# A change to a kernel

A Trainium2 kernel in Tile for eight cores. Each change is traced through the code before it is run; then its result is given, and at the end why.

## The inputs

From the reference program:

~~~python
D_MODEL = 1024
BATCH = 1
SEQ = 1024
DEPTH = 1
CHUNK = 64
D_MIX = D_MODEL
POOL_W = D_MIX // 2
POOL_WINDOWS = (2, 4, 8, 16)
N_POOL = len(POOL_WINDOWS)
POOL_GROUP = POOL_W // N_POOL
ATT_W = D_MIX - POOL_W
N_HEADS = 8
HEAD_DIM = ATT_W // N_HEADS
LEFT_CHUNKS = 8
BAND = (LEFT_CHUNKS + 1) * CHUNK
MAX_REL = 128
N_REL = 2 * MAX_REL + 1
D_FF = 2816
CONV_K = 3
PLE_DIM = 256
IN_COLS = POOL_W + 3 * ATT_W
EPS = 1e-6
kernel_name = "hybrid_pool_chunkattn_convffn_ple"
_drawn_inputs = setup_float32
def setup_float32(seed: int = 0) -> dict:
    key = jax.random.key(0)
    ks = jax.random.split(key, 20)
    f32 = jnp.float32
    nrm = lambda k, shape, s: (jax.random.normal(k, shape, f32) * s).astype(f32)
    return {
        "x": nrm(ks[0], (BATCH, SEQ, D_MODEL), 1.0),
        "p": nrm(ks[1], (DEPTH, BATCH, SEQ, PLE_DIM), 1.0),
        "norm_mix_g": 1.0 + nrm(ks[2], (DEPTH, D_MODEL), 0.02),
        "w_in": nrm(ks[3], (DEPTH, D_MODEL, IN_COLS), D_MODEL ** -0.5),
        "pool_w": nrm(ks[4], (DEPTH, N_POOL, POOL_GROUP, POOL_GROUP), POOL_GROUP ** -0.5),
        "pool_b": nrm(ks[5], (DEPTH, POOL_W), 0.01),
        "pool_scale": 1.0 + nrm(ks[6], (DEPTH, POOL_W), 0.1),
        "rel_bias": nrm(ks[7], (DEPTH, N_HEADS, N_REL), 0.5),
        "w_out": nrm(ks[8], (DEPTH, D_MIX, D_MODEL), 0.5 * D_MIX ** -0.5),
        "norm_ffn_g": 1.0 + nrm(ks[9], (DEPTH, D_MODEL), 0.02),
        "w_up": nrm(ks[10], (DEPTH, D_MODEL, 2 * D_FF), D_MODEL ** -0.5),
        "conv_w": nrm(ks[11], (DEPTH, CONV_K, D_FF), CONV_K ** -0.5),
        "conv_b": nrm(ks[12], (DEPTH, D_FF), 0.01),
        "w_down": nrm(ks[13], (DEPTH, D_FF, D_MODEL), 0.5 * D_FF ** -0.5),
        "norm_ple_g": 1.0 + nrm(ks[14], (DEPTH, D_MODEL), 0.02),
        "w_ple_gate": nrm(ks[15], (DEPTH, D_MODEL, D_MODEL), D_MODEL ** -0.5),
        "b_ple_gate": nrm(ks[16], (DEPTH, D_MODEL), 0.01),
        "w_ple": nrm(ks[17], (DEPTH, PLE_DIM, D_MODEL), 0.5 * PLE_DIM ** -0.5),
        "final_g": 1.0 + nrm(ks[18], (D_MODEL,), 0.02),
    }
def setup_float32(seed=0):
    import zlib
    import numpy as np
    out = dict(_drawn_inputs(seed))
    spreads = {}
    factors = {'norm_mix_g': 8.0,
     'pool_b': 42.288,
     'rel_bias': 3.711,
     'norm_ffn_g': 6.795,
     'conv_b': 39.396,
     'norm_ple_g': 64.0,
     'b_ple_gate': 64.0,
     'final_g': 8.423,
     'p': 2.801,
     'w_ple_gate': 4.211,
     'w_ple': 2.81}
    for name, (base, spread) in spreads.items():
        noise = np.random.default_rng([zlib.crc32(name.encode()), seed]).standard_normal(out[name].shape)
        drawn = base * np.exp(spread * noise) if base else spread * noise
        out[name] = __import__('jax').numpy.asarray(drawn.astype(out[name].dtype))
    for name, factor in factors.items():
        out[name] = (out[name] * factor).astype(out[name].dtype)
    return out
def setup_inputs():
    return {k: jnp.asarray(v).astype(jnp.bfloat16) for k, v in setup_float32(0).items()}
~~~

## The kernel

This version passes the check below.

~~~python
import numpy as np
import ml_dtypes
import concourse.bass as bass
import concourse.tile as tile
from concourse import mybir
from concourse.replica_groups import get_cc_xor_peer_info
BF = mybir.dt.bfloat16
FP = mybir.dt.float16
F32 = mybir.dt.float32
I32 = mybir.dt.int32
ACT = mybir.ActivationFunctionType
ALU = mybir.AluOpType
AX = mybir.AxisListType
EPS = 1e-6
SYNC = mybir.DependencyInfo(mybir.DependencyClass.Sync, mybir.DependencyReason.DATA)
NEG = -1e30
WINDOWS = (2, 4, 8, 16)
def input_shard_spec():
    c8 = ("core_a", "core_b", "hbm")
    return {
        "rel_bias": (None, c8, None),
        "conv_w": (None, None, c8),
        "conv_b": (None, c8),
    }
def _pool_tables():
    tab = np.zeros((8, 128, 3, 128), np.float32)
    tp = np.arange(128)[:, None]
    t = np.arange(128)[None, :]
    for r in range(8):
        win = WINDOWS[r // 2]
        inside = (tp <= t) & (tp > t - win)
        eye = (tp == t).astype(np.float32)
        tab[r, :, 0] = inside / win - eye
        tab[r, :, 1] = ((tp - 128) > t - win) / win
        tab[r, :, 2] = inside / np.minimum(t + 1, win) - eye
    return tab.reshape(8, 128, 384).astype(ml_dtypes.bfloat16)
def _consts():
    c = np.zeros((128, 3, 128), np.float32)
    c[:, 0] = np.eye(128)
    c[:, 1] = np.eye(128)[::-1]
    c[:, 2] = 1.0
    return c.reshape(128, 384).astype(ml_dtypes.bfloat16)
def _aug():
    a = np.zeros((4, 1024), np.float32)
    half = (np.arange(1024) % 128) >= 64
    a[0] = 1.0
    a[1] = np.where(half, -60000.0, 0.0)
    a[2] = 1.0
    a[3] = np.where(half, 0.0, 60000.0)
    return a.astype(np.float16)
def kernel(tc, ins, outs):
    nc = tc.nc
    out = outs[0]
    tab_d = nc.inline_tensor(_pool_tables(), name="pool_tab")
    const_d = nc.inline_tensor(_consts(), name="const_tab")
    aug_d = nc.inline_tensor(_aug(), name="aug_tab")
    ext_d = nc.dram_tensor("ext_bias", [1, 512], BF)
    pid = nc.sync.partition_id()
    me = bass.ds(pid, 1)
    pid2 = nc.scalar.partition_id()
    DMA = nc.sync.dma_start
    DMA2 = nc.scalar.dma_start
    DMA3 = nc.gpsimd.dma_start
    with (
        tc.sbuf_pool(name="sb", bufs=1) as sb,
        tc.sbuf_pool(name="w2", bufs=2) as w2,
        tc.psum_pool(name="pp", bufs=1) as pp,
    ):
        n_ps = [0]
        def ps(shape, dt=F32):
            n_ps[0] += 1
            return pp.tile(shape, dt, name=f"ps{n_ps[0]}", tag="ps", bufs=4)
        def psS(shape, dt=F32):
            n_ps[0] += 1
            return pp.tile(shape, dt, name=f"psS{n_ps[0]}", tag="S", bufs=2)
        big = sb.tile([128, 8192], BF, name="big")
        bigv = big[:].rearrange("p (h k r i) -> p h k r i", h=2, r=8, k=8)
        xs = sb.tile([128, 2, 8, 64], BF, name="xs")
        rB = sb.tile([128, 2, 8, 64], F32, name="rB")
        r2B = sb.tile([128, 8, 64], F32, name="r2B")
        rs_own = sb.tile([128, 2, 64], F32, name="rs_own")
        msend = [sb.tile([128, 8, 64], BF, name=f"msend{h}") for h in range(2)]
        mrecv = [sb.tile([128, 8, 64], BF, name=f"mrecv{h}") for h in range(2)]
        hn = [sb.tile([128, 8, 64], BF, name=f"hn{h}") for h in range(2)]
        gsend = [[sb.tile([128, 8, 64], BF, name=f"gsend{h}{j}") for j in range(3)] for h in range(2)]
        grecv = [[sb.tile([128, 8, 64], BF, name=f"grecv{h}{j}") for j in range(3)] for h in range(2)]
        Wc = sb.tile([128, 8, 1024], BF, name="Wc")
        FN = (128, 128, 96)
        shared = [big[:], Wc[:], rB[:], r2B[:]] + [m[:] for m in mrecv] + [g[:] for hh in grecv for g in hh]
        with (
            tc.collective(replica_groups=[list(range(8))], shared_outs=shared, sems=26) as cc,
            tc.manual_schedule(),
        ):
            sems = list(cc.sems)
            si = 0
            def after(dma, ins):
                tc.add_manual_dep(dma.ins, ins.ins.name, SYNC, reason="load_order")
                return dma
            def send_all(dst, src, pat):
                nonlocal si
                n = cc.remote_dma_broadcast_einops(dst, src, remote_sem=sems[si], repeat=pat)
                cc.wait_inc(sems[si], n, acquire=[dst])
                si += 1
            def a2a(dst, src):
                nonlocal si
                n = cc.remote_dma_broadcast_einops(dst, src, remote_sem=sems[si], rearrange="R p S i -> S p R i")
                cc.wait_inc(sems[si], n, acquire=[dst])
                si += 1
            def rsqrt(dst, src, x, t):
                nc.vector.tensor_scalar(x, src, 1.0 / 1024, EPS, ALU.mult, ALU.add)
                nc.vector.tensor_scalar(dst.bitcast(I32), x.bitcast(I32), -0.5, float(0x5F3759DF), ALU.mult, ALU.add)
                for _ in range(2):
                    nc.vector.scalar_tensor_tensor(t, dst, -0.5, dst, ALU.mult, ALU.mult)
                    nc.vector.tensor_tensor(t, t, x, ALU.mult)
                    nc.vector.scalar_tensor_tensor(dst, t, 1.5, dst, ALU.add, ALU.mult)
            C3 = 0.375**0.5
            def rsqrt3(dst, src, x, t, between=None):
                nc.vector.tensor_scalar(x, src, 1.0 / 1024, EPS, ALU.mult, ALU.add)
                nc.vector.tensor_scalar(dst.bitcast(I32), x.bitcast(I32), -0.5, float(0x5F3759DF), ALU.mult, ALU.add)
                nc.vector.scalar_tensor_tensor(t, dst, C3, dst, ALU.mult, ALU.mult)
                nc.vector.tensor_tensor(t, t, x, ALU.mult)
                if between is not None:
                    between()
                nc.vector.scalar_tensor_tensor(t, t, -10.0 / 3.0 * C3, t, ALU.add, ALU.mult)
                return nc.vector.scalar_tensor_tensor(dst, t, 1.875, dst, ALU.add, ALU.mult)
            def bc(col, n=64):
                return col.unsqueeze(2).to_broadcast([128, col.shape[-1], n])
            warm = sb.tile([128, 2], F32, name="warm")
            nc.vector.memset(warm[:], 0.0)
            wz = w2.tile([128, 640], BF, name="wz", tag="PT")
            nc.vector.memset(wz[:], 0.0)
            nc.scalar.activation(warm[:, 0:1], warm[:, 1:2], ACT.Exp)
            QT = sb.tile([128, 1024], FP, name="QT")
            KTn = sb.tile([128, 1024], FP, name="KTn")
            KTf = sb.tile([128, 1024], FP, name="KTf", tag="ktf")
            sc = sb.tile([128, 1], BF, name="sc")
            nc.gpsimd.memset(sc[:], 1.0)
            nc.vector.memset(QT[64:128, :], 0.0)
            nc.vector.memset(KTf[64:128, :], 0.0)
            nc.vector.memset(KTn[64:128, :], 0.0)
            def warm_pe(n):
                z = ps([128, 512])
                for _ in range(n):
                    nc.tensor.matmul(z[:], lhsT=wz[:, 0:128], rhs=wz[:, 0:512], start=True, stop=True)
            cst = sb.tile([128, 384], BF, name="cst")
            DMA2(cst[:], const_d[:])
            ident, anti, ones = cst[:, 0:128], cst[:, 128:256], cst[:, 256:384]
            x_own = sb.tile([128, 1024], BF, name="x_own", tag="x_own")
            xv = ins["x"][0].rearrange("(h r t) d -> h r t d", h=2, r=8)
            DMA(x_own[0:64, :], xv[0, me].rearrange("o t d -> (o t) d"))
            DMA2(x_own[64:128, :], xv[1, bass.ds(pid2, 1)].rearrange("o t d -> (o t) d"))
            prm = sb.tile([8, 128], BF, name="prm")
            DMA2(prm[:], ins["norm_mix_g"].rearrange("o (k c) -> (o k) c", c=128))
            prmc = sb.tile([32, 128], BF, name="prmc")
            cvr = sb.tile([4, 352], BF, name="cvr")
            wqk = sb.tile([128, 8, 128], BF, name="wqk", tag="wqk")
            wvu = sb.tile([128, 8, 128], BF, name="wvu")
            wi = ins["w_in"][0].rearrange("(k p) c -> p k c", p=128)
            def load_in(dst, base, eng=DMA, p=pid):
                return eng(dst, wi[:, :, bass.ds(p * 64 + base, 64)])
            load_in(wqk[:, :, 0:64], 512)
            load_in(wqk[:, :, 64:128], 1024)
            wug = sb.tile([128, 8, 128], BF, name="wug")
            pwo = sb.tile([128, 64], BF, name="pwo")
            DMA(wug[:], wi[:, :, bass.ds((pid // 2) * 128, 128)])
            DMA(pwo[:], ins["pool_w"][0, bass.ds(pid // 2, 1), :, bass.ds((pid % 2) * 64, 64)].rearrange("o c d -> (o c) d"))
            DMA2(ext_d[0:1, 0:128], ins["rel_bias"][0, :, 129:257])
            rb = ins["rel_bias"][0, :, 256:257]
            DMA2(ext_d[0:1, 128:256].unsqueeze(2), bass.AP(tensor=rb.tensor, offset=rb.offset, ap=[[1, 1], [0, 128], [1, 1]]))
            wqkf = sb.tile([128, 8, 128], FP, name="wqkf", tag="wqkf")
            wvuf = sb.tile([128, 8, 128], FP, name="wvuf", tag="wvuf")
            ltab = sb.tile([128, 3, 128], BF, name="ltab")
            H = sb.tile([128, 2, 128], BF, name="H")
            rsrc = ins["rel_bias"][0, :, 1:2]
            gts = sb.tile([128, 3, 1032], BF, name="gts")
            DMA3(QT[64:66, :], aug_d[0:2, :])
            DMA3(KTf[64:66, :], aug_d[2:4, :])
            DMA3(sc[64:65, 0:1], ins["rel_bias"][0, :, 256:257])
            nc.gpsimd.memset(gts[:, :, 0:8], 0.0)
            identf = sb.tile([128, 128], F32, name="identf", tag="identf")
            nc.vector.tensor_copy(identf[:], ident)
            warm_pe(8)
            xT = ps([128, 8, 128], BF)
            for k in range(8):
                nc.tensor.transpose(xT[:, k, :], x_own[:, 128 * k : 128 * k + 128], ident)
            sqx = w2.tile([128, 1024], BF, name="sqx", tag="ct")
            ss = sb.tile([128, 2], F32, name="ss")
            nc.scalar.activation(sqx[:, 0:512], x_own[:, 0:512], ACT.Square, accum_out=ss[:, 0:1])
            nc.vector.scalar_tensor_tensor(sqx[:, 512:1024], x_own[:, 512:1024], 1.0, x_own[:, 512:1024], ALU.mult, ALU.mult, accum_out=ss[:, 1:2])
            for q in range(2):
                c = slice(4 * q, 4 * q + 4)
                nc.vector.tensor_copy(xs[:, 0, c], xT[:, c, 0:64])
                send_all(bigv[:, 0, c], xs[:, 0, c], "R p k i -> S p k R i")
            hsrc = ext_d[0:1, 0:256]
            rst1 = sb.tile([128, 1], F32, name="rst1")
            rsx1 = sb.tile([128, 1], F32, name="rsx1")
            rstd1 = sb.tile([128, 1], F32, name="rstd1")
            rstt1 = sb.tile([128, 1], F32, name="rstt1")
            prmT = sb.tile([128, 64], F32, name="prmT")
            gmix = prmT[:, 0:8]
            gffn, gple, gfin = prmT[:, 16:24], prmT[:, 24:32], prmT[:, 32:40]
            tpg = ps([128, 64], BF)
            nc.tensor.transpose(tpg[:, 0:8], prm[:], ident[0:8, 0:8])
            warm_pe(4)
            nc.scalar.copy(prmT[:, 0:8], tpg[:, 0:8])
            for k in range(5):
                nc.scalar.activation(wqkf[:, k, :], wqk[:, k, :], ACT.Copy, scale=gmix[:, k : k + 1])
            nc.vector.tensor_tensor(rst1[:], ss[:, 0:1], ss[:, 1:2], ALU.add)
            rsqrt(rstd1[:], rst1[:], rsx1[:], rstt1[:])
            wuT = sb.tile([128, 8, 128], BF, name="wuT", tag="vu")
            tpu = ps([128, 8, 128], BF)
            for k in range(8):
                nc.tensor.transpose(tpu[:, k, :], wug[:, k, :], ident)
            rsb = sb.tile([128, 128], F32, name="rsb", tag="rsb")
            nc.vector.tensor_copy(rsb[:], rstd1[:].to_broadcast([128, 128]))
            prs = ps([128, 128])
            nc.tensor.transpose(prs[:], rsb[:], identf[:])
            wr = nc.vector.tensor_copy(rs_own[:].rearrange("p h i -> p (h i)"), prs[:])
            nc.vector.tensor_tensor(wqkf[:, 5:8, :], wqk[:, 5:8, :], bc(gmix[:, 5:8], 128), ALU.mult)
            nc.scalar.copy(wuT[:], tpu[:])
            after(load_in(wvu[:, :, 64:128], 1536, DMA2, pid2), wr)
            nc.scalar.copy(xs[:, 1], xT[:, :, 64:128])
            after(DMA(H[:, 0, :], bass.AP(tensor=hsrc.tensor, offset=0, ap=[[1, 128], [1, 128]])), wr)
            DMA(H[:, 1, :], bass.AP(tensor=rsrc.tensor, offset=rsrc.offset, ap=[[1, 128], [1, 128]]))
            send_all(rB[:, 0], rs_own[:, 0], "R p i -> S p R i")
            pwu = ps([128, 8, 64])
            for k in range(8):
                nc.tensor.matmul(pwu[:, k, :], lhsT=wuT[:, k, :], rhs=pwo[:], start=True, stop=True)
            nc.vector.tensor_tensor(wvuf[:, :, 0:64], pwu[:], bc(gmix), ALU.mult)
            send_all(bigv[:, 1], xs[:, 1], "R p k i -> S p k R i")
            send_all(rB[:, 1], rs_own[:, 1], "R p i -> S p R i")
            nc.gpsimd.memset(H[0:64, 1, 0:64], NEG)
            nc.gpsimd.tensor_tensor(wvuf[:, :, 64:128], wvu[:, :, 64:128], bc(gmix), ALU.mult)
            after(DMA(ltab[:].rearrange("p a b -> p (a b)"), tab_d[me].rearrange("o p f -> (o p) f")), wr)
            psb = sb.tile([128, 2], BF, name="psb")
            colS = sb.tile([128, 1], F32, name="colS")
            colB = sb.tile([128, 1], F32, name="colB")
            for i, n in enumerate(["pool_scale", "pool_b"]):
                DMA(psb[0:64, i : i + 1], ins[n][:, bass.ds(pid * 64, 64)].rearrange("o (c u) -> (o c) u", u=1))
            after(DMA(Wc[0:64], ins["w_out"][0, 0:512].rearrange("(r p) d -> p r d", p=64)), wr)
            after(DMA(Wc[64:128], ins["w_out"][0, 512:1024].rearrange("(r p) d -> p r d", p=64)), wr)
            nc.gpsimd.memset(colS[64:128], 1.0)
            nc.gpsimd.memset(colB[64:128], 0.0)
            nc.vector.tensor_scalar(QT[64:66, :], QT[64:66, :], sc[64:66, 0:1], None, ALU.mult)
            vu = sb.tile([128, 8, 128], BF, name="vu", tag="vu")
            rcol = sb.tile([128, 8], F32, name="rcol")
            def qk_mm(h, ks=range(8), pq=None):
                if pq is None:
                    pq = ps([128, 512])
                for k in ks:
                    nc.tensor.matmul(pq[:], lhsT=wqkf[:, k, :], rhs=bigv[:, h, k], start=(k == 0), stop=(k == 7))
                return pq
            def qk_out(h, pq):
                cols = slice(512 * h, 512 * h + 512)
                rv = rB[:, h].rearrange("p r i -> p (r i)")
                for e in range(2):
                    c = slice(512 * h + 256 * e, 512 * h + 256 * e + 256)
                    i = slice(256 * e, 256 * e + 256)
                    nc.vector.scalar_tensor_tensor(QT[0:64, c], pq[0:64, i], 0.125, rv[0:64, i], ALU.mult, ALU.mult)
                    nc.vector.tensor_tensor(KTn[0:64, c], pq[64:128, i], rv[64:128, i], ALU.mult)
                nc.gpsimd.tensor_copy(KTf[0:64, cols], KTn[0:64, cols])
            def vu_mm(h, ts=range(4), pvu=None):
                if pvu is None:
                    pvu = ps([128, 4, 128])
                for t in ts:
                    for k in range(8):
                        nc.tensor.matmul(pvu[:, t, :], lhsT=bigv[:, h, k, 2 * t : 2 * t + 2, :].rearrange("p r i -> p (r i)"), rhs=wvuf[:, k, :], start=(k == 0), stop=(k == 7))
                return pvu
            def row_cols(h):
                pr = ps([128, 4])
                for b in range(4):
                    nc.tensor.matmul(pr[:, b : b + 1], lhsT=rB[0:1, h, 2 * b : 2 * b + 2, :].rearrange("p r i -> p (r i)"), rhs=identf[0:1, 0:1], start=True, stop=True)
                return pr
            def row_out(h, pr):
                nc.vector.tensor_copy(rcol[:, 4 * h : 4 * h + 4], pr[:])
            def vu_out(h, pvu):
                nc.vector.tensor_tensor(vu[:, 4 * h : 4 * h + 4, :], pvu[:], bc(rcol[:, 4 * h : 4 * h + 4], 128), ALU.mult)
            st = [dict() for _ in range(8)]
            def scores(t):
                b0 = max(0, 4 - t)
                q = slice(128 * t, 128 * t + 128)
                S = psS([128, 1024])
                st[t].update(S=S, b0=b0, n=640 - 128 * b0)
                for b in range(b0, 5):
                    kb = t - 4 + b
                    ks = slice(128 * kb, 128 * kb + 128)
                    o = S[:, 128 * b : 128 * b + 128]
                    if b == 0:
                        nc.tensor.matmul(o, lhsT=QT[:, q], rhs=KTf[:, ks], start=True, stop=True)
                    elif b < 3:
                        nc.tensor.matmul(o, lhsT=QT[0:65, q], rhs=KTf[0:65, ks], start=True, stop=True)
                    else:
                        nc.tensor.matmul(o, lhsT=QT[:, q], rhs=KTn[:, ks], start=True, stop=False)
                        nc.tensor.matmul(o, lhsT=H[:, b - 3, :], rhs=anti, start=False, stop=True)
            def soft_exp(t):
                d = st[t]
                Sv = d["S"][:, 128 * d["b0"] : 640]
                nm = w2.tile([128, 1], F32, name="nm", tag="nm", bufs=3)
                nc.vector.tensor_reduce(nm[:], Sv, AX.X, ALU.max, negate=True)
                d["P"] = w2.tile([128, 640], BF, name="P", tag="P", bufs=3)
                d["sm"] = w2.tile([128, 1], F32, name="sm", tag="sm", bufs=3)
                nc.scalar.activation(d["P"][:, : d["n"]], Sv, ACT.Exp, bias=nm[:, 0:1], accum_out=d["sm"][:, 0:1])
            def soft_norm(t):
                d = st[t]
                rs = w2.tile([128, 1], F32, name="rs", tag="rs")
                nc.vector.reciprocal(rs[:], d["sm"][:])
                nc.vector.tensor_scalar(d["P"][:, : d["n"]], d["P"][:, : d["n"]], rs[:, 0:1], None, ALU.mult)
            def flip(t):
                d = st[t]
                n = d["n"]
                pt = ps([128, 640], BF)
                PT = w2.tile([128, 640], BF, name="PT", tag="PT")
                d["PT"] = PT
                for b in range(n // 128):
                    nc.tensor.transpose(pt[:, 128 * b : 128 * b + 128], d["P"][:, 128 * b : 128 * b + 128], ident)
                d["cp"] = (pt, PT, n)
            def flip_copy(t):
                pt, PT, n = st[t]["cp"]
                if t in (0, 2, 3, 4, 7):
                    nc.scalar.copy(PT[:, :n], pt[:, :n])
                else:
                    nc.vector.tensor_copy(PT[:, :n], pt[:, :n])
            def values(t):
                d = st[t]
                nb = d["n"] // 128
                po = ps([128, 128])
                d["po"] = po
                nc.tensor.matmul(po[0:64, :], lhsT=vu[:, t, 0:64], rhs=ltab[:, 2 if t == 0 else 0, :], start=True, stop=(t == 0))
                if t > 0:
                    nc.tensor.matmul(po[0:64, :], lhsT=vu[:, t - 1, 0:64], rhs=ltab[:, 1, :], start=False, stop=True)
                for b in range(nb):
                    nc.tensor.matmul(po[64:128, :], lhsT=vu[:, t - nb + 1 + b, 64:128], rhs=d["PT"][:, 128 * b : 128 * b + 128], start=(b == 0), stop=(b == nb - 1))
            def values_out(t):
                h, tt = divmod(t, 4)
                return nc.scalar.activation(msend[h][:, 2 * tt : 2 * tt + 2, :].rearrange("p s i -> p (s i)"), st[t]["po"][:], ACT.Identity, bias=colB[:, 0:1], scale=colS[:, 0:1])
            mx = [dict(), dict()]
            def mix_mm(h, i):
                pm = ps([128, 4, 64])
                mx[h]["pm", i] = pm
                for o in range(4):
                    oc = 128 * (4 * i + o)
                    for r in range(8):
                        nc.tensor.matmul(pm[:, o, :], lhsT=Wc[:, r, oc : oc + 128], rhs=mrecv[h][:, r, :], start=(r == 0), stop=(r == 7))
            def mix_res(h, i):
                c = slice(4 * i, 4 * i + 4)
                if i == 0:
                    mx[h]["hr"] = sb.tile([128, 8, 64], F32, name=f"hr{h}")
                    mx[h]["sq"] = w2.tile([128, 8, 64], BF, name="sq", tag="sq")
                    if h == 1:
                        mx[h]["hg"] = w2.tile([128, 8, 64], F32, name="hg", tag="th", bufs=1)
                hr, sq = mx[h]["hr"], mx[h]["sq"]
                nc.vector.tensor_tensor(hr[:, c], mx[h]["pm", i][:], xs[:, h, c], ALU.add)
                if h == 0:
                    nc.vector.tensor_tensor(hn[0][:, c], hr[:, c], bc(gffn[:, c]), ALU.mult)
                    send_all(bigv[:, 0, c], hn[0][:, c], "R p k i -> S p k R i")
                else:
                    nc.gpsimd.tensor_tensor(mx[h]["hg"][:, c], hr[:, c], bc(gffn[:, c]), ALU.mult)
                nc.scalar.activation(sq[:, c], hr[:, c], ACT.Square)
            def mix_sum(h):
                pn = ps([128, 64])
                mx[h]["pn"] = pn
                for k in range(8):
                    nc.tensor.matmul(pn[:], lhsT=ones, rhs=mx[h]["sq"][:, k, :], start=(k == 0), stop=(k == 7))
            def mix_norm(h, between=None):
                x = w2.tile([128, 64], F32, name="rsx", tag="rsx")
                t = w2.tile([128, 64], F32, name="rst", tag="rst")
                rstd = w2.tile([128, 64], F32, name="rstd", tag="rstd")
                r2 = rsqrt3(rstd[:], mx[h]["pn"][:], x[:], t[:], between)
                if h == 0:
                    send_all(r2B[:], rstd[:], "R p i -> S p R i")
                    load_wd(0, r2)
                    load_wd(1, r2)
                    return
                w = nc.vector.tensor_tensor(hn[h][:], mx[h]["hg"][:], rstd[:].unsqueeze(1).to_broadcast([128, 8, 64]), ALU.mult)
                send_all(bigv[:, h], hn[h][:], "R p k i -> S p k R i")
                return w
            wple = sb.tile([128, 2, 1024], BF, name="wple")
            p_own = sb.tile([128, 256], BF, name="p_own", tag="p_own")
            pT = sb.tile([128, 2, 128], BF, name="pT", tag="pT")
            pl = sb.tile([128, 2, 8, 64], F32, name="pl")
            def ple_t():
                tp = ps([128, 2, 128], BF)
                for k in range(2):
                    nc.tensor.transpose(tp[:, k, :], p_own[:, 128 * k : 128 * k + 128], ident)
                nc.vector.tensor_copy(pT[:], tp[:])
            plps = []
            def ple_mm(h):
                if h == 0:
                    plps.append(psS([128, 2, 8, 64]))
                for o in range(8):
                    for k in range(2):
                        nc.tensor.matmul(plps[0][:, h, o, :], lhsT=wple[:, k, 128 * o : 128 * o + 128], rhs=pT[:, k, 64 * h : 64 * h + 64], start=(k == 0), stop=(k == 1))
            def ple_out():
                for h in range(2):
                    nc.scalar.mul(pl[:, h], plps[0][:, h], 0.5)
            wg = sb.tile([128, 8, 352], BF, name="wg")
            wv = sb.tile([128, 8, 352], BF, name="wv")
            wu = ins["w_up"][0].rearrange("(k p) f -> p k f", p=128)
            wd = sb.tile([128, 8, 3, 1024], BF, name="wd")
            wds = ins["w_down"][0].rearrange("(r f) d -> f r d", r=8)
            wpg = [None, None]
            pv = ins["p"][0, 0].rearrange("(h r t) d -> h r t d", h=2, r=8)
            def load_ple():
                for h in range(2):
                    DMA(p_own[64 * h : 64 * h + 64, :], pv[h, me].rearrange("o t d -> (o t) d"))
                for b in range(4):
                    DMA(rcol[:, 4 + b : 5 + b], rB[0:1, 1, 2 * b : 2 * b + 2, :].rearrange("p r i -> p (r i)").unsqueeze(2))
                DMA(wple[:], ins["w_ple"][0].rearrange("(k p) d -> p k d", p=128))
            def load_up(w):
                after(DMA(wg[:], wu[:, :, bass.ds(pid * 352, 352)]), w)
                after(DMA(wv[:], wu[:, :, bass.ds(pid * 352 + 2816, 352)]), w)
            def load_wd(i, ins_):
                j, rr = divmod(i, 2)
                after(DMA(wd[0 : FN[j], 4 * rr : 4 * rr + 4, j, :], wds[128 * j : 128 * j + FN[j], 4 * rr : 4 * rr + 4, :]), ins_)
            def load_gate(i, ins_):
                wpg[i] = sb.tile([128, 4, 1024], BF, name=f"wpg{i}", tag=f"w8{i}")
                after(DMA(wpg[i][:], ins["w_ple_gate"][0, 512 * i : 512 * i + 512].rearrange("(k p) d -> p k d", p=128)), ins_)
            load_ple()
            q0 = qk_mm(0)
            r0 = row_cols(0)
            qk_out(0, q0)
            nc.gpsimd.tensor_copy(colS[0:64], psb[0:64, 0:1])
            nc.gpsimd.tensor_tensor(colB[0:64], psb[0:64, 0:1], psb[0:64, 1:2], ALU.mult)
            for i, n in enumerate(["norm_ffn_g", "norm_ple_g"]):
                DMA3(prmc[8 * i : 8 * i + 8, :], ins[n].rearrange("o (k c) -> (o k) c", c=128))
            DMA3(prmc[16:24, :], ins["final_g"].rearrange("(k c) -> k c", c=128))
            DMA3(cvr[0:3, :], ins["conv_w"][0])
            DMA3(cvr[3:4, :], ins["conv_b"][:])
            tpr = ps([128, 64], BF)
            cvT = sb.tile([128, 3, 4], F32, name="cvT")
            tpc = ps([128, 3, 4], BF)
            dg = sb.tile([128, 8, 128], BF, name="dg", tag="wqk")
            def params():
                nc.tensor.transpose(tpr[:, 0:24], prmc[0:24, :], ident[0:24, 0:24])
                nc.vector.tensor_copy(prmT[:, 16:40], tpr[:, 0:24])
                for j in range(3):
                    nc.tensor.transpose(tpc[0 : FN[j], j, :], cvr[0:4, 128 * j : 128 * j + FN[j]], ident[0:4, 0:4])
                nc.vector.tensor_copy(cvT[:, 0:2], tpc[:, 0:2])
                nc.vector.tensor_copy(cvT[0:96, 2], tpc[0:96, 2])
            scores(0)
            scores(1)
            soft_exp(0)
            soft_exp(1)
            row_out(0, r0)
            v0 = vu_mm(0, (0, 1))
            soft_norm(0)
            vu_mm(0, (2, 3), v0)
            scores(2)
            scores(3)
            flip(0)
            soft_norm(1)
            flip(1)
            soft_exp(2)
            flip_copy(0)
            vu_out(0, v0)
            flip_copy(1)
            soft_exp(3)
            q1 = qk_mm(1)
            soft_norm(2)
            soft_norm(3)
            values(0)
            values_out(0)
            flip(2)
            flip_copy(2)
            values(1)
            values_out(1)
            flip(3)
            flip_copy(3)
            qk_out(1, q1)
            v1 = vu_mm(1, (0, 1))
            values(2)
            values_out(2)
            scores(4)
            scores(5)
            soft_exp(4)
            vu_mm(1, (2, 3), v1)
            values(3)
            load_up(values_out(3))
            a2a(mrecv[0][:], msend[0][:])
            soft_exp(5)
            soft_norm(4)
            vu_out(1, v1)
            flip(4)
            scores(6)
            flip_copy(4)
            soft_norm(5)
            soft_exp(6)
            params()
            ple_t()
            mix_mm(0, 0)
            flip(5)
            scores(7)
            flip_copy(5)
            mix_res(0, 0)
            values(4)
            values_out(4)
            soft_exp(7)
            soft_norm(6)
            mix_mm(0, 1)
            mix_res(0, 1)
            ple_mm(0)
            flip(6)
            flip_copy(6)
            soft_norm(7)
            values(5)
            values_out(5)
            ple_mm(1)
            flip(7)
            flip_copy(7)
            values(6)
            values_out(6)
            mix_sum(0)
            values(7)
            values_out(7)
            a2a(mrecv[1][:], msend[1][:])
            mix_norm(0)
            nc.scalar.activation(warm[:, 0:1], warm[:, 1:2], ACT.Gelu)
            ple_out()
            upd = {}
            def up_mm(h, j, es=range(2)):
                f = FN[j]
                if (h, j) not in upd:
                    upd[h, j] = psS([128, 2, 512])
                for e in es:
                    for k in range(8):
                        nc.tensor.matmul(upd[h, j][0:f, e, :], lhsT=(wg, wv)[e][:, k, 128 * j : 128 * j + f], rhs=bigv[:, h, k], start=(k == 0), stop=(k == 7))
            def up_gate(h, j):
                f = FN[j]
                pu = upd[h, j]
                o = 8 + 512 * h
                ct = w2.tile([128, 512], F32, name="ct", tag="ct")
                val = pu[0:f, 1, :]
                if h == 0:
                    rv = r2B[0:f].rearrange("p r i -> p (r i)")
                    ev = nc.vector.tensor_tensor(gts[0:f, j, o : o + 512], pu[0:f, 0, :], rv, ALU.mult)
                    vs = w2.tile([128, 512], F32, name="vs", tag="vs")
                    val = vs[0:f]
                    nc.vector.tensor_tensor(val, pu[0:f, 1, :], rv, ALU.mult)
                    nc.scalar.activation(ct[0:f], gts[0:f, j, o : o + 512], ACT.Identity, bias=cvT[0:f, j, 3:4], scale=cvT[0:f, j, 2:3])
                else:
                    ev = nc.scalar.copy(gts[0:f, j, o : o + 512], pu[0:f, 0, :])
                    nc.scalar.activation(ct[0:f], pu[0:f, 0, :], ACT.Identity, bias=cvT[0:f, j, 3:4], scale=cvT[0:f, j, 2:3])
                    if j == 0:
                        val = w2.tile([128, 512], F32, name="vs", tag="vs")[0:f]
                        nc.vector.tensor_copy(val, pu[0:f, 1, :])
                return ev, ct, val
            def up_conv(h, j, ct, val):
                f = FN[j]
                o = 8 + 512 * h
                nc.vector.scalar_tensor_tensor(ct[0:f], gts[0:f, j, o - 1 : o + 511], cvT[0:f, j, 1:2], ct[0:f], ALU.mult, ALU.add)
                nc.vector.scalar_tensor_tensor(ct[0:f], gts[0:f, j, o - 2 : o + 510], cvT[0:f, j, 0:1], ct[0:f], ALU.mult, ALU.add)
                ge = w2.tile([128, 512], F32, name="ge", tag="ge")
                nc.scalar.activation(ge[0:f], ct[0:f], ACT.Gelu)
                return ge
            def up_send(h, j, ge, val):
                f = FN[j]
                nc.vector.tensor_tensor(gsend[h][j][0:f].rearrange("p s i -> p (s i)"), ge[0:f], val, ALU.mult)
                a2a(grecv[h][j][0:f], gsend[h][j][0:f])
            bgz = None
            for h in range(2):
                for j in range(3):
                    if (h, j) != (0, 1):
                        up_mm(h, j)
                    if (h, j) == (0, 0):
                        mix_mm(1, 0)
                        mix_mm(1, 1)
                    ev, ct, val = up_gate(h, j)
                    if (h, j) == (0, 0):
                        mix_res(1, 0)
                        mix_res(1, 1)
                    ge = up_conv(h, j, ct, val)
                    if (h, j) != (0, 0):
                        up_send(h, j, ge, val)
                    i = 3 * h + j
                    if i == 0:
                        load_wd(2, ev)
                        bgz = sb.tile([128, 1024], BF, name="bgz", tag="ktf")
                        nc.gpsimd.memset(bgz[:], 0.0)
                        up_mm(0, 1, (0,))
                        mix_sum(1)
                        hn1 = mix_norm(1)
                        up_send(0, 0, ge, val)
                        up_mm(0, 1, (1,))
                        nc.gpsimd.tensor_tensor(dg[:], ident.unsqueeze(1).to_broadcast([128, 8, 128]), bc(gfin, 128), ALU.mult)
                        load_wd(3, hn1)
                        DMA(bgz[0:1, :], ins["b_ple_gate"][:])
                    elif 1 < i < 4:
                        load_wd(i + 2, ev)
                    elif i >= 4:
                        load_gate(i - 4, ev)
            dn = [dict(), dict()]
            mhalf = sb.tile([128, 1], F32, name="mhalf")
            nc.gpsimd.memset(mhalf[:], -0.5)
            otok = sb.tile([128, 1024], BF, name="otok", tag="x_own")
            def down_mm(h, j, os):
                if "pd" not in dn[h]:
                    if h == 0:
                        pd = ps([128, 8, 64])
                        dn[h]["pd"] = [pd[:, 0:4, :], pd[:, 4:8, :]]
                    else:
                        dn[h]["pd"] = [psS([128, 4, 64])[:] for _ in range(2)]
                pd = dn[h]["pd"]
                f = FN[j]
                for o in os:
                    for r in range(8):
                        nc.tensor.matmul(
                            pd[o // 4][:, o % 4, :],
                            lhsT=wd[0:f, r, j, 128 * o : 128 * o + 128],
                            rhs=grecv[h][j][0:f, r, :],
                            start=(j == 0 and o % (8 - 4 * h) == 0 and r == 0),
                            stop=(j == 2 and o % (8 - 4 * h) == 7 - 4 * h and r == 7),
                            skip_group_check=True,
                        )
            HALF = (slice(0, 4), slice(4, 8))
            def down_out(h):
                h2 = sb.tile([128, 8, 64], F32, name=f"h2{h}", tag=("wqkf", "wvuf")[h])
                sq = w2.tile([128, 8, 64], BF, name="sq", tag="sq")
                hp = w2.tile([128, 8, 64], BF, name="hp", tag="hp")
                dn[h].update(h2=h2, sq=sq, hp=hp)
                for i, c in enumerate(HALF):
                    nc.vector.tensor_tensor(h2[:, c], dn[h]["pd"][i], mx[h]["hr"][:, c], ALU.add)
                    nc.scalar.activation(sq[:, c], h2[:, c], ACT.Square)
                    if i == 0:
                        nc.vector.tensor_tensor(hp[:, c], h2[:, c], bc(gple[:, c]), ALU.mult)
                nc.vector.tensor_tensor(hp[:, c], h2[:, c], bc(gple[:, c]), ALU.mult)
            def down_norm(h):
                pn = ps([128, 64])
                for k in range(8):
                    if h == 0 and k == 4:
                        down_mm(1, 0, range(4, 8))
                    nc.tensor.matmul(pn[:], lhsT=ones, rhs=dn[h]["sq"][:, k, :], start=(k == 0), stop=(k == 7))
                x = w2.tile([128, 64], F32, name="rsx", tag="rsx")
                t = w2.tile([128, 64], F32, name="rst", tag="rst")
                rstd = w2.tile([128, 64], F32, name="rstd", tag="rstd")
                rsqrt3(rstd[:], pn[:], x[:], t[:])
                sd = w2.tile([128, 64], BF, name="sd", tag="sd")
                nc.vector.tensor_tensor(sd[:], x[:], rstd[:], ALU.mult)
                dn[h].update(rstd=rstd, sd=sd)
            def gate_mm(h, kh, oh):
                if "pg" not in dn[h]:
                    dn[h]["pg"] = [ps([128, 4, 64]) for _ in range(2)]
                pg = dn[h]["pg"][oh]
                for o in range(4):
                    for k in range(4):
                        oc = 128 * (4 * oh + o)
                        nc.tensor.matmul(pg[:, o, :], lhsT=wpg[kh][:, k, oc : oc + 128], rhs=dn[h]["hp"][:, 4 * kh + k, :], start=(kh == 0 and o == 0 and k == 0), stop=False, skip_group_check=True)
            def gate_bias(h, oh):
                for o in range(4):
                    oc = 128 * (4 * oh + o)
                    nc.tensor.matmul(dn[h]["pg"][oh][:, o, :], lhsT=bgz[:, oc : oc + 128], rhs=dn[h]["sd"][:], start=False, stop=(o == 3), skip_group_check=True)
            def gate_elem(h):
                d = dn[h]
                z = w2.tile([128, 8, 64], F32, name="th", tag="th", bufs=1)
                hb = w2.tile([128, 8, 64], BF, name="hb", tag="hb")
                sq = w2.tile([128, 8, 64], BF, name="sq", tag="sq")
                d.update(hb=hb, sqf=sq)
                for oh, c in enumerate(HALF):
                    nc.vector.tensor_tensor(z[:, c], d["pg"][oh][:], d["rstd"][:].unsqueeze(1).to_broadcast([128, 4, 64]), ALU.mult)
                    nc.scalar.activation(z[:, c], z[:, c], ACT.Tanh, scale=0.5)
                for oh, c in enumerate(HALF):
                    nc.vector.scalar_tensor_tensor(z[:, c], z[:, c], 1.0, pl[:, h, c], ALU.add, ALU.mult)
                    nc.vector.tensor_tensor(hb[:, c], d["h2"][:, c], z[:, c], ALU.add)
                    nc.scalar.activation(sq[:, c], hb[:, c], ACT.Square)
            def gate_fin(h, pieces):
                d = dn[h]
                sl = slice(64 * h, 64 * h + 64)
                pn = ps([128, 1])
                po = [ps([128, 512]) for _ in range(2)]
                for q in range(2):
                    for k in range(4 * q, 4 * q + 4):
                        nc.tensor.matmul(po[k // 4][sl, 128 * (k % 4) : 128 * (k % 4) + 128], lhsT=d["hb"][:, k, :], rhs=dg[:, k, :], start=True, stop=True)
                    for k in range(4 * q, 4 * q + 4):
                        nc.tensor.matmul(pn[sl, :], lhsT=d["sqf"][:, k, :], rhs=ones[:, 0:1], start=(k == 0), stop=(k == 7))
                rf = sb.tile([128, 1], F32, name=f"rf{h}")
                xv_ = sb.tile([128, 1], F32, name=f"xv{h}")
                nc.vector.tensor_scalar(xv_[sl], pn[sl, :], 1.0 / 1024, EPS, ALU.mult, ALU.add)
                nc.gpsimd.tensor_tensor(rf[sl], xv_[sl], mhalf[sl], ALU.pow)
                fin = Wc[:]
                ov = out[0].rearrange("(h r t) d -> h t r d", h=2, r=8)
                w = 1024 // pieces
                cols = [slice(w * c, w * c + w) for c in range(pieces)]
                if h == 0:
                    for q in range(2):
                        nc.scalar.activation(otok[sl, 512 * q : 512 * q + 512], po[q][sl, :], ACT.Copy, scale=rf[sl, 0:1])
                    for cs in cols:
                        send_all(fin[sl, :, cs], otok[sl, cs], "R p d -> S p R d")
                else:
                    for q in range(2):
                        nc.scalar.activation(fin[sl, 0, cols[2 * q]], po[q][sl, 0:256], ACT.Copy, scale=rf[sl, 0:1])
                        nc.vector.tensor_scalar(fin[sl, 0, cols[2 * q + 1]], po[q][sl, 256:512], rf[sl, 0:1], None, ALU.mult)
                    to_root(fin, sl, cols)
                for cs in cols:
                    DMA(ov[h][:, :, cs], fin[sl, :, cs])
            def to_root(fin, sl, cols):
                ss_ = sems[si : si + len(cols)]
                for arm in tc.SwitchCoreId([mybir.EngineType.Pool], n=512):
                    r = arm.logical % 8
                    root = arm.logical - r
                    if r:
                        peer = get_cc_xor_peer_info(arm.logical, r, node_id_4=arm.node_id_4)
                        for s_, cs in zip(ss_, cols):
                            cc.remote_dma(
                                fin[sl, r, cs],
                                fin[sl, 0, cs],
                                remote_sem=s_,
                                pid=peer.peer_pid,
                                routing_id=peer.peer_routing_id,
                                dma_engine_mask=peer.peer_dma_mask,
                            )
                    else:
                        total = sum(get_cc_xor_peer_info(root + q, q, node_id_4=arm.node_id_4).peer_dma_mask.bit_count() for q in range(1, 8))
                        for s_, cs in zip(ss_, cols):
                            cc.wait_inc(s_, total, acquire=[fin[sl, 1:8, cs]])
            O8 = range(8)
            for j in range(3):
                down_mm(0, j, O8)
            down_out(0)
            down_mm(1, 0, range(4))
            down_norm(0)
            for kh in range(2):
                for oh in range(2):
                    gate_mm(0, kh, oh)
            gate_bias(0, 0)
            gate_bias(0, 1)
            gate_elem(0)
            down_mm(1, 1, O8)
            gate_fin(0, 1)
            down_mm(1, 2, O8)
            down_out(1)
            gate_mm(1, 0, 0)
            down_norm(1)
            gate_mm(1, 0, 1)
            gate_mm(1, 1, 0)
            gate_mm(1, 1, 1)
            gate_bias(1, 0)
            gate_bias(1, 1)
            gate_elem(1)
            gate_fin(1, 4)
~~~

## The check

Each version is built for the chip and then run in the instruction-level simulator with its race detector on. The run must end, and the outputs must be finite and agree with the reference within bounds. A version can fail by a data race, a semaphore race, a deadlock, NaN or inf, wrong values, a read of memory that it has not written, or a refusal by the build. The simulator fills memory that was never written with NaN and refuses most reads of bytes that still belong to an earlier tile. Tile gives a tile its slot at its first write; tiles of one tag take their slots in the order in which the code first writes them, while other ready work may be reordered; a deadlock over slots is found when the kernel is built.

## Change 1, to the kernel above

~~~diff
--- before.py
+++ after.py
@@ -162,7 +162,7 @@
             load_in(wqk[:, :, 64:128], 1024)
             wug = sb.tile([128, 8, 128], BF, name="wug")
             pwo = sb.tile([128, 64], BF, name="pwo")
-            DMA(wug[:], wi[:, :, bass.ds((pid // 2) * 128, 128)])
+            DMA(wug[:, 0:4], wi[:, 0:4, bass.ds((pid // 2) * 128, 128)])
             DMA(pwo[:], ins["pool_w"][0, bass.ds(pid // 2, 1), :, bass.ds((pid % 2) * 64, 64)].rearrange("o c d -> (o c) d"))
             DMA2(ext_d[0:1, 0:128], ins["rel_bias"][0, :, 129:257])
             rb = ins["rel_bias"][0, :, 256:257]
@@ -189,8 +189,9 @@
             nc.vector.scalar_tensor_tensor(sqx[:, 512:1024], x_own[:, 512:1024], 1.0, x_own[:, 512:1024], ALU.mult, ALU.mult, accum_out=ss[:, 1:2])
             for q in range(2):
                 c = slice(4 * q, 4 * q + 4)
-                nc.vector.tensor_copy(xs[:, 0, c], xT[:, c, 0:64])
+                wx = nc.vector.tensor_copy(xs[:, 0, c], xT[:, c, 0:64])
                 send_all(bigv[:, 0, c], xs[:, 0, c], "R p k i -> S p k R i")
+            after(DMA(wug[:, 4:8], wi[:, 4:8, bass.ds((pid // 2) * 128, 128)]), wx)
             hsrc = ext_d[0:1, 0:256]
             rst1 = sb.tile([128, 1], F32, name="rst1")
             rsx1 = sb.tile([128, 1], F32, name="rsx1")
@@ -208,25 +209,28 @@
             nc.vector.tensor_tensor(rst1[:], ss[:, 0:1], ss[:, 1:2], ALU.add)
             rsqrt(rstd1[:], rst1[:], rsx1[:], rstt1[:])
             wuT = sb.tile([128, 8, 128], BF, name="wuT", tag="vu")
-            tpu = ps([128, 8, 128], BF)
-            for k in range(8):
-                nc.tensor.transpose(tpu[:, k, :], wug[:, k, :], ident)
+            def fold_u(q):
+                c = slice(4 * q, 4 * q + 4)
+                tpu = ps([128, 4, 128], BF)
+                for k in range(4):
+                    nc.tensor.transpose(tpu[:, k, :], wug[:, 4 * q + k, :], ident)
+                nc.scalar.copy(wuT[:, c], tpu[:])
+                pwu = ps([128, 4, 64])
+                for k in range(4):
+                    nc.tensor.matmul(pwu[:, k, :], lhsT=wuT[:, 4 * q + k, :], rhs=pwo[:], start=True, stop=True)
+                nc.vector.tensor_tensor(wvuf[:, c, 0:64], pwu[:], bc(gmix[:, c]), ALU.mult)
             rsb = sb.tile([128, 128], F32, name="rsb", tag="rsb")
             nc.vector.tensor_copy(rsb[:], rstd1[:].to_broadcast([128, 128]))
             prs = ps([128, 128])
             nc.tensor.transpose(prs[:], rsb[:], identf[:])
             wr = nc.vector.tensor_copy(rs_own[:].rearrange("p h i -> p (h i)"), prs[:])
             nc.vector.tensor_tensor(wqkf[:, 5:8, :], wqk[:, 5:8, :], bc(gmix[:, 5:8], 128), ALU.mult)
-            nc.scalar.copy(wuT[:], tpu[:])
+            fold_u(0)
             after(load_in(wvu[:, :, 64:128], 1536, DMA2, pid2), wr)
             nc.scalar.copy(xs[:, 1], xT[:, :, 64:128])
             after(DMA(H[:, 0, :], bass.AP(tensor=hsrc.tensor, offset=0, ap=[[1, 128], [1, 128]])), wr)
             DMA(H[:, 1, :], bass.AP(tensor=rsrc.tensor, offset=rsrc.offset, ap=[[1, 128], [1, 128]]))
             send_all(rB[:, 0], rs_own[:, 0], "R p i -> S p R i")
-            pwu = ps([128, 8, 64])
-            for k in range(8):
-                nc.tensor.matmul(pwu[:, k, :], lhsT=wuT[:, k, :], rhs=pwo[:], start=True, stop=True)
-            nc.vector.tensor_tensor(wvuf[:, :, 0:64], pwu[:], bc(gmix), ALU.mult)
             send_all(bigv[:, 1], xs[:, 1], "R p k i -> S p k R i")
             send_all(rB[:, 1], rs_own[:, 1], "R p i -> S p R i")
             nc.gpsimd.memset(H[0:64, 1, 0:64], NEG)
@@ -419,6 +423,7 @@
             q0 = qk_mm(0)
             r0 = row_cols(0)
             qk_out(0, q0)
+            fold_u(1)
             nc.gpsimd.tensor_copy(colS[0:64], psb[0:64, 0:1])
             nc.gpsimd.tensor_tensor(colB[0:64], psb[0:64, 0:1], psb[0:64, 1:2], ALU.mult)
             for i, n in enumerate(["norm_ffn_g", "norm_ple_g"]):
@@ -591,7 +596,6 @@
             dn = [dict(), dict()]
             mhalf = sb.tile([128, 1], F32, name="mhalf")
             nc.gpsimd.memset(mhalf[:], -0.5)
-            otok = sb.tile([128, 1024], BF, name="otok", tag="x_own")
             def down_mm(h, j, os):
                 if "pd" not in dn[h]:
                     if h == 0:
@@ -617,12 +621,19 @@
                 sq = w2.tile([128, 8, 64], BF, name="sq", tag="sq")
                 hp = w2.tile([128, 8, 64], BF, name="hp", tag="hp")
                 dn[h].update(h2=h2, sq=sq, hp=hp)
-                for i, c in enumerate(HALF):
-                    nc.vector.tensor_tensor(h2[:, c], dn[h]["pd"][i], mx[h]["hr"][:, c], ALU.add)
+                parts = (HALF[0], slice(4, 6), slice(6, 8)) if h == 1 else HALF
+                for c in parts:
+                    i = c.start // 4
+                    nc.vector.tensor_tensor(h2[:, c], dn[h]["pd"][i][:, c.start - 4 * i : c.stop - 4 * i], mx[h]["hr"][:, c], ALU.add)
                     nc.scalar.activation(sq[:, c], h2[:, c], ACT.Square)
-                    if i == 0:
+                    if c.start == 0:
                         nc.vector.tensor_tensor(hp[:, c], h2[:, c], bc(gple[:, c]), ALU.mult)
+                c = HALF[1]
                 nc.vector.tensor_tensor(hp[:, c], h2[:, c], bc(gple[:, c]), ALU.mult)
+                if h == 1:
+                    h2p = w2.tile([128, 2, 64], F32, name="h2p", tag="h2p", bufs=1)
+                    dn[h]["h2p"] = h2p
+                    nc.gpsimd.tensor_tensor(h2p[:], h2[:, 6:8], pl[:, h, 6:8], ALU.add)
             def down_norm(h):
                 pn = ps([128, 64])
                 for k in range(8):
@@ -657,20 +668,28 @@
                 for oh, c in enumerate(HALF):
                     nc.vector.tensor_tensor(z[:, c], d["pg"][oh][:], d["rstd"][:].unsqueeze(1).to_broadcast([128, 4, 64]), ALU.mult)
                     nc.scalar.activation(z[:, c], z[:, c], ACT.Tanh, scale=0.5)
-                for oh, c in enumerate(HALF):
+                if h == 1:
+                    nc.gpsimd.tensor_tensor(z[:, 6:8], z[:, 6:8], pl[:, h, 6:8], ALU.mult)
+                    nc.gpsimd.tensor_tensor(hb[:, 6:8], z[:, 6:8], d["h2p"][:], ALU.add)
+                for c in (HALF[0], slice(4, 6)) if h == 1 else HALF:
                     nc.vector.scalar_tensor_tensor(z[:, c], z[:, c], 1.0, pl[:, h, c], ALU.add, ALU.mult)
                     nc.vector.tensor_tensor(hb[:, c], d["h2"][:, c], z[:, c], ALU.add)
+                for c in HALF:
                     nc.scalar.activation(sq[:, c], hb[:, c], ACT.Square)
-            def gate_fin(h, pieces):
+            def gate_fin_mm(h):
                 d = dn[h]
                 sl = slice(64 * h, 64 * h + 64)
                 pn = ps([128, 1])
                 po = [ps([128, 512]) for _ in range(2)]
+                d.update(pn=pn, po=po)
                 for q in range(2):
                     for k in range(4 * q, 4 * q + 4):
                         nc.tensor.matmul(po[k // 4][sl, 128 * (k % 4) : 128 * (k % 4) + 128], lhsT=d["hb"][:, k, :], rhs=dg[:, k, :], start=True, stop=True)
                     for k in range(4 * q, 4 * q + 4):
                         nc.tensor.matmul(pn[sl, :], lhsT=d["sqf"][:, k, :], rhs=ones[:, 0:1], start=(k == 0), stop=(k == 7))
+            def gate_fin(h, pieces):
+                sl = slice(64 * h, 64 * h + 64)
+                pn, po = dn[h]["pn"], dn[h]["po"]
                 rf = sb.tile([128, 1], F32, name=f"rf{h}")
                 xv_ = sb.tile([128, 1], F32, name=f"xv{h}")
                 nc.vector.tensor_scalar(xv_[sl], pn[sl, :], 1.0 / 1024, EPS, ALU.mult, ALU.add)
@@ -681,18 +700,20 @@
                 cols = [slice(w * c, w * c + w) for c in range(pieces)]
                 if h == 0:
                     for q in range(2):
-                        nc.scalar.activation(otok[sl, 512 * q : 512 * q + 512], po[q][sl, :], ACT.Copy, scale=rf[sl, 0:1])
-                    for cs in cols:
-                        send_all(fin[sl, :, cs], otok[sl, cs], "R p d -> S p R d")
+                        nc.scalar.activation(fin[sl, 0, 512 * q : 512 * q + 512], po[q][sl, :], ACT.Copy, scale=rf[sl, 0:1])
                 else:
-                    for q in range(2):
-                        nc.scalar.activation(fin[sl, 0, cols[2 * q]], po[q][sl, 0:256], ACT.Copy, scale=rf[sl, 0:1])
-                        nc.vector.tensor_scalar(fin[sl, 0, cols[2 * q + 1]], po[q][sl, 256:512], rf[sl, 0:1], None, ALU.mult)
-                    to_root(fin, sl, cols)
-                for cs in cols:
-                    DMA(ov[h][:, :, cs], fin[sl, :, cs])
+                    for e in range(2):
+                        cs = slice(256 * e, 256 * e + 256)
+                        nc.scalar.activation(fin[sl, 0, cols[e]], po[0][sl, cs], ACT.Copy, scale=rf[sl, 0:1])
+                        nc.vector.tensor_scalar(fin[sl, 0, cols[2 + e]], po[1][sl, cs], rf[sl, 0:1], None, ALU.mult)
+                    cols = [cols[i] for i in (0, 2, 1, 3)]
+                to_root(fin, sl, cols)
+                for i, cs in enumerate(cols):
+                    (DMA, DMA2)[i % 2 == 0 and h == 1](ov[h][:, :, cs], fin[sl, :, cs])
             def to_root(fin, sl, cols):
+                nonlocal si
                 ss_ = sems[si : si + len(cols)]
+                si += len(cols)
                 for arm in tc.SwitchCoreId([mybir.EngineType.Pool], n=512):
                     r = arm.logical % 8
                     root = arm.logical - r
@@ -724,15 +745,17 @@
             gate_bias(0, 1)
             gate_elem(0)
             down_mm(1, 1, O8)
-            gate_fin(0, 1)
             down_mm(1, 2, O8)
             down_out(1)
+            gate_fin_mm(0)
             gate_mm(1, 0, 0)
             down_norm(1)
+            gate_fin(0, 1)
             gate_mm(1, 0, 1)
             gate_mm(1, 1, 0)
             gate_mm(1, 1, 1)
             gate_bias(1, 0)
             gate_bias(1, 1)
             gate_elem(1)
+            gate_fin_mm(1)
             gate_fin(1, 4)
~~~

### Trace

1. Diff, in order.
 - `wug` load becomes two DMAs on the sync queue, the second tied to `wx`.
 - `fold_u(q)` replaces the `tpu`/`pwu` code: two half-size `ps` tiles per call, writing `wuT` and `wvuf` halves. `fold_u(1)` follows `qk_out(0, q0)`.
 - `otok` (tag `x_own`) goes.
 - `down_out(1)` works in three parts and adds `h2p` (tag `h2p`, 512 bytes) on Pool.
 - `gate_elem(1)` moves columns 6:8 to Pool.
 - `gate_fin` splits: `gate_fin_mm` holds the matmuls into `pn` and two `po` (tag `ps`).
 - The h = 0 output goes through `to_root` instead of `send_all`; `si` now advances in `to_root`; h = 1 output DMAs alternate queues.
 - Tail order: `down_out(1)`, `gate_fin_mm(0)`, `gate_mm(1, 0, 0)`, `down_norm(1)`, `gate_fin(0, 1)`, the rest.

2. `wug` halves. k 0:4 are read by `fold_u(0)` and k 4:8 by `fold_u(1)`, each loaded by a DMA written earlier. Can the dependency on `wx` stall the sync queue? `wx` needs `xT`, which needs `x_own` and `cst`, loaded before it. No cycle; closed.

3. `fold_u` slots. First writes run z, `xT`, `tpg`, z, `prs`, `tpu`, `pwu`. At `fold_u(0)`, `xT` is still live until `nc.scalar.copy(xs[:, 1], ...)`, which the scalar queue holds after the `wuT` copy. Live tiles are at most `xT`, `prs`, `tpu`, `pwu`: four, and `tpg` and both warm tiles are already finished. In `fold_u(1)` the live tiles are `q0`, `r0`, `tpu`, `pwu`: four again. `v0` is first written after `row_out(0, r0)` and the `pwu` evacuation are in the program. `wuT` shares tag `vu` with `vu`, first written by `vu_out(0, v0)`, after the last `wuT` read. `wvuf` columns 0:64 for all eight k precede `vu_mm(0, ...)`. Closed.

4. Space. `h2p` adds 512 bytes. Large `sb` tiles: 109056 (`wd` through `Wc`) + 29872 (`QT` through `vu`) + 40960 (`hr`, `wple`, `p_own`, `pT`, `pl`, `wg`, `wv`, `wpg`) = 179888. `w2` tags come to 28928, and small tiles with 32-byte rounding about 2048. That is 210864, and 211376 with `h2p`, against about 208 KiB by the Trainium skill's SBUF page. It fits.

5. `down_out(1)` arithmetic. Parts 0:4, 4:6, 6:8 give i = 0, 1, 1 and `pd` slices 0:4, 0:2, 2:4. `h2p` = h2 + pl, and Pool then forms tanh·pl + h2p = h2 + pl(1 + tanh), the same value. All Pool operands are in SBUF. Both squares in `gate_elem` are written after `hb` is complete. Closed.

6. `to_root` for h = 0. `pieces` = 1 gives one slice 0:1024. Semaphores: five sends up to `rB[:, 1]`, then `mrecv[0]` makes 6, two `hn[0]` halves 8, `mrecv[1]` 9, `r2B` 10, `hn[1]` 11, six `up_send` 17. So h = 0 takes `sems[17]` and h = 1 takes 18 to 21, of 26. With `nonlocal si` they are distinct. Does a peer overwrite the root's `Wc` while `mix_mm(1, ...)` still reads it? The sender first needed the root's `gsend[0][2]`, whose up matmuls follow `mix_mm(1, ...)` on TensorE; matmuls complete in program order by the Trainium skill's tensor engine page. Ordered. The root's Pool wait needs only peers' `gate_fin(0, 1)`, and those need data the root sent earlier. No cross-core cycle.

7. h = 1 columns. `cols[e]` takes `po[0]` and `cols[2 + e]` takes `po[1]`; widths are 256. The order (0, 2, 1, 3) is shared by sends and output DMAs. Closed.

8. Tail slots, tag `ps`, `bufs=4`. Before `gate_fin_mm(0)`, `pd` of h = 0, `down_norm(0)`'s `pn` and both `pg` of h = 0 have their readers earlier in the program, in `down_out(0)`, `down_norm(0)` and `gate_elem(0)`. `pd` of h = 1 is in tag `S`. So all four slots can be free. Then:
 - `gate_fin_mm(0)` first writes `po[0]`, `pn`, `po[1]`: three slots.
 - `gate_mm(1, 0, 0)` first writes `pg[0]` of h = 1: the fourth.
 - `down_norm(1)` does `pn = ps([128, 64])` and its matmul writes it: a fifth.

9. Can one of the four be released in time? `pg[0]` is read by `gate_elem(1)`, much later, and its remaining accumulation also comes after. The old `pn` is read only by `nc.vector.tensor_scalar(xv_[sl], pn[sl, :], ...)` in `gate_fin(0, 1)`. Both `po` are read by `nc.scalar.activation(fin[sl, 0, ...], po[q][sl, :], ..., scale=rf[sl, 0:1])`; `rf` comes from Pool's `pow` on `xv_`, hence also behind that vector line. `gate_fin(0, 1)` is written after `down_norm(1)`.

10. Vector order. Inside `down_norm(1)`, `rsqrt3(rstd[:], pn[:], ...)` and the `sd` multiply come first on VectorE; the `xv_` line comes after. `rsqrt3` reads the fifth tile, whose matmuls wait for a slot, and every slot waits for the `xv_` line or something later. The cycle: matmul of `pn`(h = 1), slot, `xv_`, VectorE behind `rsqrt3`, matmul of `pn`(h = 1).

11. Could `xv_` be issued ahead? It is ready once `gate_fin_mm(0)` ends, so free reordering would open the cycle. The block runs under `tc.manual_schedule()`, whose name and the hand-interleaved calls (split `up_mm` parts) point to written order per engine. No other `ps` stretch traced above needs more than four live tiles in written order. In the earlier tail, `gate_fin(0, 1)` read its `pn` and `po` before `gate_mm(1, 0, 0)`, so at most three slots were held there.

12. Weighing. Space, values, semaphores and cross-core order close. Five live tiles against four slots in steps 8 to 10 do not, given written order on VectorE, and this would be met at build on every core. The forecast is a deadlock over `ps` slots; the remaining doubt is whether the scheduler lifts `xv_` over `rsqrt3`.

Verdict before the run: it deadlocks (chance of passing: 14 in 100).

### Result

The version deadlocked.

~~~text
concourse.bass_interp.DeadlockException: Deadlock detected!
Tile ps66_1636 (needed by I-1637, InstMatmult from kernel.py::642) is waiting for a slot of tag 'ps' of pool 'pp' (bufs=4); all of that tag's slots are held by ps61_1599, ps62_1600, ps63_1601, ps64_1618.
If the tiles on a line above must be live at the same time, raise bufs= for their tag or give some of them another tag.
Core 0, ins I-1638, InstMatmult from kernel.py::642 deadlocked waiting for instruction I-1637, InstMatmult from kernel.py::642 to start in instruction I-1638
Core 0, ins I-1639, InstMatmult from kernel.py::642 deadlocked waiting for instruction I-1638, InstMatmult from kernel.py::642 to start in instruction I-1639
Core 0, ins I-1648, InstTensorScalarPtr from kernel.py::118 deadlocked waiting for instruction I-1644, InstMatmult from kernel.py::642 to complete in instruction I-1648
Core 0, ins I-1649, InstTensorScalarPtr from kernel.py::119 deadlocked waiting for instruction I-1648, InstTensorScalarPtr from kernel.py::118 to complete in instruction I-1649
Core 0, ins I-1650, InstTensorScalarPtr from kernel.py::120 deadlocked waiting for instruction I-1
~~~

## Trying a fix

Steps 8 to 10 found this: ps66 is the `pn` of `down_norm(1)`, first written by I-1637. ps61, ps62 and ps63 are `pn` and `po` of `gate_fin_mm(0)`, ps64 is `pg[0]`. I-1648 is `rsqrt3`; moving the `xv_` read ahead of it frees ps61.

~~~diff
--- before.py
+++ after.py
@@ -688,10 +688,11 @@
                     for k in range(4 * q, 4 * q + 4):
                         nc.tensor.matmul(pn[sl, :], lhsT=d["sqf"][:, k, :], rhs=ones[:, 0:1], start=(k == 0), stop=(k == 7))
+                xv_ = sb.tile([128, 1], F32, name=f"xv{h}")
+                nc.vector.tensor_scalar(xv_[sl], pn[sl, :], 1.0 / 1024, EPS, ALU.mult, ALU.add)
+                d["xv"] = xv_
             def gate_fin(h, pieces):
                 sl = slice(64 * h, 64 * h + 64)
-                pn, po = dn[h]["pn"], dn[h]["po"]
+                po, xv_ = dn[h]["po"], dn[h]["xv"]
                 rf = sb.tile([128, 1], F32, name=f"rf{h}")
-                xv_ = sb.tile([128, 1], F32, name=f"xv{h}")
-                nc.vector.tensor_scalar(xv_[sl], pn[sl, :], 1.0 / 1024, EPS, ALU.mult, ALU.add)
                 nc.gpsimd.tensor_tensor(rf[sl], xv_[sl], mhalf[sl], ALU.pow)
                 fin = Wc[:]
~~~

The `xv_` line now precedes `rsqrt3` on VectorE and needs only matmuls written before it, so the fifth tile takes the slot of ps61. `pg[1]` then takes a slot freed by `rsqrt3` or a `po` copy, neither of which needs it. No space is added and values stay. The remaining risk is a fault in the h = 0 `to_root` that the deadlock hid; its semaphore, 17, is distinct from 18 to 21. Chance of passing: 86 in 100.

The patched version passed the check.

The run confirms that four slots of tag `ps` suffice once `xv_` is read ahead of `rsqrt3`, and that no fault hidden behind the deadlock showed in the check, the h = 0 `to_root` included; the patched version was not run on a chip. The patch cures the fault for the check. It keeps every part of the change and gives up only the place of `xv_` behind `down_norm(1)` on VectorE.

## Why change 1 failed

The rule that decides the case is the check's own: a tile takes its slot at its first write, and tiles of one tag are first written in the order of the code. With `bufs=4`, a fifth first write needs a release that does not itself wait for the fifth tile. The kernel before the change had `gate_fin(0, 1)` ahead of `gate_mm(1, 0, 0)`, so the readers of `pn` and both `po` came first.

On a chip. The build stops while the instructions are being ordered, so no program exists and nothing reaches a chip.

The trace in hindsight. Steps 8 to 10 decided it, and they hold. A phrase in step 6 is false and lies beside the fault: "the root's Pool wait". As called here, `cc.wait_inc` only declares that the semaphore will gain its count and holds no engine, inside a switch arm too; it is the output DMAs, which read `fin[sl, 1:8, cs]` later, that wait for the count. Step 6's finding of no cross-core cycle stands, and the patched version passed with that `to_root`. Step 4's sums recount to 211376 bytes (211392 if `gts`, 6192 bytes, is also rounded up to 32, which still fits), and step 6's seventeen earlier semaphores recount too. Step 11 rested on a guess, the meaning of `tc.manual_schedule()`; the deadlock shows that `xv_` was not lifted over `rsqrt3`, and the patched version, which writes it ahead of `rsqrt3`, bears that out. The trace named no second fault, and the run of the patched version showed none.

To carry over. When a change splits a function so that its PSUM matmuls move ahead of other first writes of the same tag and its readers move behind them, count the tiles live at each first write against `bufs`. Where the new tile would exceed it, check that at least one slot's release waits for nothing that needs the new tile, neither through data nor through the order of an engine behind the new tile's writer or reader.
